# A change to a kernel

A Trainium2 kernel in raw Bass. Each change is traced through the code before it is run; then its result is given, and at the end why.

## The inputs

From the reference program:

~~~python
D_MODEL = 1024
BATCH = 1
SEQ = 512
DEPTH = 1
F32 = jnp.float32
CHUNK = 64
N_BRANCH = 4
BRANCH_WIDTH = D_MODEL
EPS = 1e-6
SSM_HEAD_DIM = 64
SSM_HEADS = BRANCH_WIDTH // SSM_HEAD_DIM
SSM_GROUPS = 4
SSM_STATE = 128
SSM_CONV = 4
SSM_XBC = BRANCH_WIDTH + 2 * SSM_GROUPS * SSM_STATE
LRU_BLOCKS = 16
LRU_BLOCK = BRANCH_WIDTH // LRU_BLOCKS
LRU_CONV = 4
LRU_C = 8.0
RET_HEADS = 8
RET_QK_DIM = 64
RET_V_DIM = BRANCH_WIDTH // RET_HEADS
RET_QK = RET_HEADS * RET_QK_DIM
ROPE_BASE = 10000.0
RWKV_HEAD = 64
RWKV_HEADS = BRANCH_WIDTH // RWKV_HEAD
RWKV_W_LORA = 64
RWKV_A_LORA = 64
RWKV_G_LORA = 128
RWKV_IN = 3 * BRANCH_WIDTH + RWKV_W_LORA + RWKV_A_LORA + RWKV_G_LORA
RWKV_LN_EPS = 64e-5
D_FF = 256 * ((8 * D_MODEL // 3 + 255) // 256)
FFN_CONV = 3
IN_SPLITS = (BRANCH_WIDTH, SSM_XBC, SSM_HEADS,
             BRANCH_WIDTH, BRANCH_WIDTH,
             RET_QK, RET_QK, BRANCH_WIDTH, BRANCH_WIDTH,
             RWKV_IN,
             N_BRANCH * D_MODEL)
def setup_inputs(seed=0):
    out = dict(first_inputs(seed))
    for name, value in second_inputs(seed + 1).items():
        if name != "x":
            out[name + "_2"] = value
    return out
def setup_inputs(seed=0):
    import zlib
    import numpy as np
    out = dict(_drawn_inputs(seed))
    spreads = {}
    factors = {'mix_norm_2': 8.0,
     'w_in_2': 5.684,
     'a_cmp_pos_k_2': 8.0,
     'a_cmp_w1_k_2': 8.0,
     'a_cmp_w2_k_2': 8.0,
     'a_cmp_pos_v_2': 8.0,
     'a_cmp_w1_v_2': 8.0,
     'a_cmp_w2_v_2': 8.0,
     'b_sinks_2': 64.0,
     'c_q_norm_2': 8.0,
     'c_w_q_up_2': 8.0,
     'c_kv_norm_2': 8.0,
     'c_w_kv_up_2': 8.0,
     'w_branch_gate_2': 8.0,
     'w_branch_a_2': 7.421,
     'w_branch_b_2': 8.0,
     'w_branch_c_2': 8.0,
     'w_out_2': 5.061,
     'ffn_norm_2': 52.82,
     'ple_norm_2': 64.0,
     'w_ple_gate_2': 39.464,
     'p_2': 8.0,
     'w_ple_proj_2': 8.0}
    for name, (base, spread) in spreads.items():
        noise = np.random.default_rng([zlib.crc32(name.encode()), seed]).standard_normal(out[name].shape)
        drawn = base * np.exp(spread * noise) if base else spread * noise
        out[name] = __import__('jax').numpy.asarray(drawn.astype(out[name].dtype))
    for name, factor in factors.items():
        out[name] = (out[name] * factor).astype(out[name].dtype)
    return out
~~~

## The kernel

This version passes the check below. Parts that the changes do not touch are left out, as marked.

~~~python
from contextlib import ExitStack
import numpy as np
import concourse.bass as bass
from concourse import mybir
F32 = mybir.dt.float32
F32R = mybir.dt.float32r
BF16 = mybir.dt.bfloat16
I32 = mybir.dt.int32
ALU = mybir.AluOpType
ACT = mybir.ActivationFunctionType
AXX = mybir.AxisListType.X
MUL, ADD, SUB, MAXOP, MINOP = ALU.mult, ALU.add, ALU.subtract, ALU.max, ALU.min
S = 512
# ... lines 14 to 96 left out
    same = (p[:, None] // 64) == (l[None, :] // 64)
# ... lines 98 to 107 left out
class Done:
    def __init__(self, nc, ctx, known):
        self.nc, self.ctx, self.known = nc, ctx, known
        self.sem, self.count, self.at = {}, {}, {}
# ... lines 112 to 114 left out
    def semaphore(self, name):
        if name not in self.sem:
            self.sem[name] = self.ctx.enter_context(self.nc.semaphore("s_%s_done" % name))
            self.count[name] = 0
        return self.sem[name]
    def up(self, name, *key, by=1):
        s = self.semaphore(name)
        self.count[name] += by
        if key:
            self.here(name, *key)
        return s, by
# ... lines 126 to 128 left out
    def due(self, e, *keys):
        need = {}
        for k in keys:
            if k is OWN:
                name, v = e, self.count[e]
            elif k is None or self.known is None:
                continue
            else:
                name, v = k[0], self.known[k]
            if v > self.passed[e].get(name, 0):
                need[name] = max(v, need.get(name, 0))
        self.passed[e].update(need)
        return [(self.semaphore(n), v) for n, v in need.items()]
class Ring:
    def __init__(self, slots, known, after=()):
        self.slots, self.after = slots, list(after)
        self.known = known
        self.n, self.held = 0, set()
        self.at, self.before, self.freed = {}, {}, {}
        self.owner = [None] * len(slots)
    def take(self, *key, hold=False):
        while self.n % len(self.slots) in self.held:
            self.n += 1
# ... lines 152 to 170 stand in the diff
class Weights:
    def __init__(self, T, raw, hi, lo, plan):
        self.T, self.raw, self.hi, self.lo = T, raw, hi, lo
        self.known, self.plan, self.place = plan, [], {}
        self.next = {"act": 0, "dve": 0}
    def take(self, key, name, idx, kt, c0=0, c1=0):
        n = len(self.plan)
# ... lines 178 to 180 left out
        assert key not in self.place, key
# ... lines 182 to 209 left out
def attention_steps(jobs):
    line, side, done = [], [], []
# ... lines 212 to 257 left out
def build(nc, T, known=None):
    with ExitStack() as ctx:
        D = Done(nc, ctx, known and known["done"])
        up, due, here = D.up, D.due, D.here
        rings = {}
        def ring(name, slots, after=()):
            rings[name] = Ring(slots, known and known["rings"][name], after)
            return rings[name]
        def ends(stage):
            return [(e, "end", stage) for e in ENGINES[:4]]
        TT, TS, STT = nc.vector.tensor_tensor, nc.vector.tensor_scalar, nc.vector.scalar_tensor_tensor
# ... lines 269 to 271 left out
        ACTV = nc.scalar.activation
        MM, TR = nc.tensor.matmul, nc.tensor.transpose
        names = []
        def sb(c, name, width, parts=128, dt=F32):
            names.append(name)
            return c.enter_context(nc.sbuf_tensor("%s_%d" % (name, len(names)), [parts, width], dt))[:, :]
        def tiles(ap, n=S):
            return [ap[:, i * n:(i + 1) * n] for i in range(ap.shape[1] // n)]
        def bc(ap, n):
            return ap.unsqueeze(2).to_broadcast([ap.shape[0], ap.shape[1], n])
        def bmid(ap, n):
            return ap.unsqueeze(1).to_broadcast([ap.shape[0], n, ap.shape[1]])
        def r3(ap, n):
# ... lines 285 to 291 stand in the diff
                    sb(ctx, "wlo", NSPL * SLOT, dt=F32R), known and known["plan"])
        with ExitStack() as c1:
            HBh, YSB, MGB, HBl = (sb(c1, n, 8 * S, dt=F32R if n[0] == "H" else F32) for n in ("HBh", "YSB", "MGB", "HBl"))
        with ExitStack() as c1:
            sb(c1, "below", 16 * S)
            ckpB = pairs(c1, "ckpB", 2)
        YS = sb(ctx, "YS", 8 * S)
        Xt, Yt = tiles(X), tiles(YS)
# ... lines 300 to 302 left out
        def C(name, a=0, b=None):
            w = dict(CONSTS)[name]
            return CT[:, CCOL[name] + a:CCOL[name] + (w if b is None else b)]
        def row(h):
            return C("ident")[:, h:h + 1].to_broadcast([128, 128])
        with ExitStack() as c1:
            with ExitStack() as c3:
                U = pairs(c3, "u", 8)
            with ExitStack() as c3:
                KR, BK = sb(c3, "KR", 8 * 1024), sb(c3, "BK", 8 * 1024)
                KR5 = KR.rearrange("p (j c s t) -> p j c s t", j=8, c=8, s=2)
# ... lines 314 to 318 left out
                with ExitStack() as c2:
# ... lines 320 to 322 left out
                    UVs = [sb(c2, "UV", 1024).rearrange("p (j i v) -> p j i v", j=8, i=2) for _ in range(2)]
                    NLr = [sb(c2, "NL", 512) for _ in range(3)]
                    NC_, Xj, P1, RS, ST, STn = (sb(c2, n, 512) for n in ("NCc", "Xj", "P1", "RSs", "ST", "STn"))
# ... lines 326 to 348 left out
                MMt, XD, XE = tiles(sb(c4, "MM", 4 * S)), sb(c4, "XD", 1024), sb(c4, "XE", 1024)
# ... lines 350 to 371 left out
        with ExitStack() as c1:
# ... lines 373 to 388 left out
            with ExitStack() as c2:
                ZC = sb(c2, "ZC", S)
                tmp2, oab = tiles(sb(c2, "tmp2", 4 * S)), tiles(sb(c2, "oab", 2 * S))
                with ExitStack() as c3:
# ... lines 393 to 401 left out
                    ptA = tiles(sb(c3, "ptb", 3 * S))
# ... lines 403 to 406 left out
                with ExitStack() as c3:
                    QALL, KALL = sb(c3, "QALL", 8 * S), sb(c3, "KALL", 8 * S)
                    QH, KH = tiles(QALL), tiles(KALL)
                    CV = sb(c3, "CV", 2048).rearrange("p (c n) -> p c n", c=4)
                    ckpx = [ckpA, ckpB]
                    pbL, ptL = tmp2[0:3], tiles(sb(c3, "ptl", 2 * S)) + tmp2[3:4]
                    smL = [sb(c3, "sml%d" % i, 24) for i in range(3)]
                op = pairs(c2, "op", 12)
            with ExitStack() as c2:
                tmp3, ACCt, tsq = tiles(sb(c2, "tmp3", 6 * S)), sb(c2, "ACCt", S), tiles(sb(c2, "tsq", 2 * S))
                act2 = pairs(c2, "act2", 11)
                PLE = sb(c2, "ple", 2 * S)
        def lo_key(tag, j):
# ... lines 420 to 425 stand in the diff
        KBx = [YS[:, 0:1088], YSB[:, 0:1088]]
        KB4x = [x[:, 0:1024].rearrange("p (l g n) -> p l g n", l=16, g=2) for x in KBx]
        TBx, OCx = [m[0:4] for m in Mx], [m[0:4] for m in Mx]
        mp2x = [Hx[1], Hx[0]]
        ZCx = [m[4:8] + [ZC] for m in Mx]
        def late_norm(tag, w, outs, sq):
            return dict(tag=tag, w=w, outs=outs, sq=sq, acc=ACCt if sq is tsq else ACCf)
        LN = {
            "ha": dict(tag="ha", w=lambda j: P("norm_mix", j), outs=U, sq=(Pp, Pi), acc=at_),
# ... lines 435 to 483 left out
        def mla_jobs(l):
# ... lines 485 to 488 left out
            return [dict(qb=qb, qs=slice(128 * qb, 128 * qb + 128), needs=needs, vneeds=[("act", "cv", st, qb)], pb=pbL, pt=ptL, key=("ml", l, qb),
                         apart=qb % 2, prior=[dict(key=("ml", l, qb - 2))] if qb > 1 else [],
# ... lines 491 to 500 left out
                        next(nxt, None)
                for _ in nxt:
                    pass
        def tensor_program(pe):
            def bank(*key, hold=False):
                b = PS.take(*key, hold=hold)
# ... lines 507 to 512 stand in the diff
                for s in due("pe", ("dve", "wlo", w)):
                    pe.wait_ge(*s)
                for k in ks or range(n):
                    x = rhs[k0 + k]
                    for s in due("pe", *hk(k0 + k)):
                        pe.wait_ge(*s)
# ... lines 519 to 540 left out
            def proj_tok(tag, name, g0, lhs, hk, cols, idx=(), beside=iter(())):
                banks = [bank(tag, c, hold=True) for c in range(4)]
# ... lines 543 to 616 left out
            def prep(c, blk):
                u = c % 2
                cols = slice(256 * blk, 256 * blk + 256)
                xi3, xj3, p13 = (r3(a[:, cols], 64) for a in (Xis[u], Xj, P1))
                nls = [r3(x[:, cols], 64) for x in NLr]
                mine = [(jj, i, lo, sl) for jj in range(4) for i, lo, sl in halves]
# ... lines 623 to 634 left out
                b3 = r3(bank("bt", c, blk), 128)
                for jj in range(4):
                    ins = TR(b3[:, jj, :], BK5[:, 4 * blk + jj, c, :, :].rearrange("p s t -> p (s t)"), C("ident"))
                ins.then_inc(*up("pe", "bt", c, blk))
                b3 = r3(bank("vt", c, blk), 128)
                for jj in range(4):
                    ins = TR(b3[:, jj, :], VFt[4 * blk + jj][:, c // 2 * 128:c // 2 * 128 + 128], C("ident"))
                ins.then_inc(*up("pe", "vt", c, blk))
                b3 = r3(bank("x", c, blk, 0)[:, 0:256], 64)
                for s in due("pe", ("dve", "lvl", c, blk, 0)):
                    pe.wait_ge(*s)
                for jj, i, lo, sl in mine:
                    ins = MM(b3[sl, jj, :], nls[0][sl, jj, :], C("x0")[sl, :], start=True, stop=True)
                ins.then_inc(*up("pe", "x", c, blk, 0))
# ... lines 649 to 695 stand in the diff
                    b3 = r3(bank("S", c), 64)
                    for s in due("pe", ("act", "uv", c, 1)):
                        pe.wait_ge(*s)
                    for j, i, lo, sl in each:
                        ins = MM(b3[sl, j, :], BT[:, j, lo:lo + 64], UV[:, j, i, :], start=True, stop=True)
                    ins.then_inc(*up("pe", "S", c))
                b3 = r3(bank("O", c), 64)
                for s in due("pe", ("act", "uv", c, 1)):
                    pe.wait_ge(*s)
                for j, i, lo, sl in each:
                    ins = MM(b3[sl, j, :], UV[:, j, i, :], GT[:, j, i, 64:128], start=(j == 0), stop=(c == 0 and j == 7))
                if c:
                    for j, i, lo, sl in each:
                        ins = MM(b3[sl, j, :], st3[sl, j, :], KR5[sl, j, c, 1, :], start=False, stop=(j == 7))
# ... lines 710 to 865 left out
            def ret():
# ... lines 867 to 879 left out
                def scores(p, jb):
                    n, banks = S - 128 * jb, [bank("rs", 2 * p + i, jb) for i in range(2)]
                    for s in due("pe", ("dve", "rope", "rqk", 7)):
                        pe.wait_ge(*s)
                    for i, lo, sl in halves:
                        MM(banks[i][:, 0:n], RK[p][sl, 128 * jb:128 * jb + 128], RQ[p][sl, 128 * jb:S], start=True,
                           stop=True).then_inc(*up("pe", "rs", 2 * p + i, jb))
# ... lines 887 to 1074 left out
            def attend(l, jobs, side):
                banks, over = {}, []
# ... lines 1077 to 1232 left out
        def scalar_program(act):
            def load(dst, name, src, *key):
                act.dma_start(dst, src).then_inc(*up(name, "ld", *key, by=16))
            def split_hi(n):
                for need in due("act", ("wr%d" % (n % NRAW), n), ("pe", "w", n - NSPL) if n >= NSPL else None):
                    act.wait_ge(*need)
                ACTV(W.pair_of(n)[0], W.raw_of(n), ACT.Copy).then_inc(*up("act", "whi", n))
# ... lines 1240 to 1242 left out
            def evac(key, dst, fn, mark, rows=128, cols=S, **kw):
                for need in due("act", ("pe", *key)):
                    act.wait_ge(*need)
                ACTV(dst, PS.of(*key)[0:rows, 0:cols], fn, **kw).then_inc(*up("act", *mark))
                PS.free(key, ("act", *mark))
            def rw():
# ... lines 1249 to 1255 left out
                for j in range(8):
                    for need in due("act", ("x%d" % (j // 2), "ld")):
                        act.wait_ge(*need)
                    ACTV(U[j][0], Xt[j], ACT.Identity, bias=ZERO, scale=ha["w"](j)).then_inc(*up("act", "hi", "ha", j))
# ... lines 1260 to 1273 left out
                def shift(i, mu, out):
                    for need in due("act", ("pe", "rw", i), ("dve", "rr", i) if i < EARLY else None):
                        act.wait_ge(*need)
                    ACTV(out, PS.of("rw", i), ACT.Identity, bias=ZERO,
                         scale=DP[:, mu:mu + 1]).then_inc(*up("act", "sh", i))
# ... lines 1279 to 1286 left out
                def square_kk(j):
                    for need in due("act", ("dve", "sh", 2 + j), ("pe", "kk", j - 2) if j >= 2 else None):
                        act.wait_ge(*need)
                    ACTV((rec, Lc)[j % 2], Xt[j], ACT.Square, scale=P("rwkv_k_k", j)).then_inc(*up("act", "kk", j))
                for j in range(8):
# ... lines 1292 to 1295 left out
                    ACTV(Ha[j][0], Yt[4 + j % 3], ACT.Copy).then_inc(*up("act", "hi", "hb", j))
# ... lines 1297 to 1306 left out
                ACTV(BSR[0:16, :], Pp[0:16, :], ACT.Copy).then_inc(*up("act", "rnh"))
                def first_kr(j):
                    for need in due("act", ("dve", "kn", j)):
                        act.wait_ge(*need)
                    ACTV(KR5[:, j, :, 0, 0], r3(rec, 64)[:, :, 0], ACT.Copy).then_inc(*up("act", "kr", j))
                for j in range(8):
# ... lines 1313 to 1324 left out
                    ACTV(km, at_, ACT.Identity, bias=DP[:, 42 + j:43 + j],
                         scale=P("rwkv_k_a", j)).then_inc(*up("act", "ka", j))
# ... lines 1327 to 1330 left out
                    ACTV(Pp, Lc, ACT.Exp, scale=-KAPPA).then_inc(*up("act", "pp", j))
                    for need in due("act", OWN):
                        act.wait_ge(*need)
                    ACTV(PC3[:, j, :], r3(Pp, 64)[:, :, 63], ACT.Copy).then_inc(*up("act", "pc", j))
                    ACTV(Pi, Lc, ACT.Exp, scale=KAPPA).then_inc(*up("act", "pi", j))
# ... lines 1336 to 1339 left out
            def prep(c, blk):
                cols, js = slice(256 * blk, 256 * blk + 256), slice(4 * blk, 4 * blk + 4)
                BT, UV = BTs[c % 2], UVs[c % 2]
                if c == 0 and blk == 1:
                    for need in due("act", ("pe", "rk", 7)):
                        act.wait_ge(*need)
                    ACTV(BSR[0:16, :], PL[0:16, :], ACT.Copy).then_inc(*up("act", "bsh"))
# ... lines 1347 to 1349 left out
                for i, lo, sl in halves:
# ... lines 1351 to 1353 left out
                    ACTV(r3(NC_[:, cols], 64)[sl, :, :], r3(PS.of(*key), 128)[bl, :, 0:64],
                         ACT.Copy).then_inc(*up("act", "nc", c, blk, i))
# ... lines 1356 to 1358 left out
                ACTV(BT[:, js, :], r3(PS.of("bt", c, blk), 128), ACT.Copy).then_inc(*up("act", "bt", c, blk))
                PS.free(("bt", c, blk), ("act", "bt", c, blk))
                b3, th = r3(PS.of("vt", c, blk), 128), slice(64 * (c % 2), 64 * (c % 2) + 64)
                for need in due("act", ("pe", "vt", c, blk)):
                    act.wait_ge(*need)
                for i, lo, sl in halves:
                    ACTV(UV[sl, js, i, :], b3[th, :, lo:lo + 64], ACT.Copy).then_inc(*up("act", "vt", c, blk, i))
                PS.free(("vt", c, blk), ("act", "vt", c, blk, 1))
                yield
                yield
# ... lines 1369 to 1387 stand in the diff
                    act.wait_ge(*need)
                ACTV(o3[:, :, c * 64:(c + 1) * 64], r3(PS.of("O", c), 64), ACT.Copy).then_inc(*up("act", "o", c))
                PS.free(("O", c), ("act", "o", c))
            def post():
                for need in due("act", *ends("ch")):
                    act.wait_ge(*need)
                load(G2, "g2", T["g2"])
                def hn_hi(j):
                    for need in due("act", ("dve", "sc", "hn", j)):
                        act.wait_ge(*need)
                    ACTV(H[j][0], rtmp[j % 4], ACT.Copy).then_inc(*up("act", "hi", "hn", j))
# ... lines 1399 to 1406 left out
                ACTV(sqt[0][0:16, :], PL[0:16, :], ACT.Sqrt, bias=LNEPS[0:16], scale=1.0 / 64).then_inc(*up("act", "vr"))
# ... lines 1408 to 1411 left out
                ACTV(BSR[0:16, :], sqt[0][0:16, :], ACT.Copy).then_inc(*up("act", "vrh"))
                here("act", "end", "po")
            def merge(m, before):
# ... lines 1415 to 1424 left out
                for j in range(8):
                    for need in due("act", ("dve", *result(m, j))):
                        act.wait_ge(*need)
                    if m:
                        ACTV(yp[j][0], Yt[j], ACT.Copy).then_inc(*up("act", "hi", st, j))
                    else:
                        ACTV(yp[j][0], Yt[j], ACT.Identity, bias=ZERO,
                             scale=P("ssm_norm", j)).then_inc(*up("act", "hi", st, j))
# ... lines 1433 to 1453 left out
                for j in range(8):
# ... lines 1455 to 1460 left out
                    if m == 2:
                        for need in due("act", ("dve", "mt", st, j)):
                            act.wait_ge(*need)
                        ACTV(mp[j][0], Mt[j], ACT.Copy).then_inc(*up("act", "hi", "wo", j))
                here("act", "end", st)
            def softplus(x, tmp4, tag):
# ... lines 1467 to 1470 left out
                ACTV(e, e, ACT.Exp, scale=-1.0).then_inc(*up("act", "spe", tag))
# ... lines 1472 to 1474 left out
            def mamba():
# ... lines 1476 to 1486 left out
                for j in range(16):
# ... lines 1488 to 1491 left out
                    ACTV(out, PS.of("mam", j), ACT.Identity, bias=P("ssm_conv_b", j),
                         scale=P("ssm_conv_w", 48 + j)).then_inc(*up("act", "cv", "mam", j))
# ... lines 1494 to 1500 left out
                for c in range(4):
# ... lines 1502 to 1519 left out
                    for j in range(8):
                        ins = ACTV(xs3[:, j, 128 * c:128 * c + 128], xs3[:, j, 128 * c:128 * c + 128], ACT.Copy,
                                   scale=P("ssm_d", j))
                    ins.then_inc(*up("act", "dx", c))
                here("act", "end", "ms")
            def lru():
# ... lines 1526 to 1530 left out
                for j in range(8):
# ... lines 1532 to 1536 left out
                    ACTV(xc[j], PS.of("lx", j), ACT.Identity, bias=P("lru_conv_b", j),
                         scale=P("lru_conv_w", 24 + j)).then_inc(*up("act", "cv", "lx", j))
# ... lines 1539 to 1545 left out
                for j in range(8):
                    for need in due("act", ("act", "ra", j)):
                        act.wait_ge(*need)
                    ACTV(lt[j], ra[j], ACT.Tanh, scale=LP[:, 8 + j:9 + j]).then_inc(*up("act", "lt", j))
                    for need in due("act", OWN):
                        act.wait_ge(*need)
                    ACTV(ra[j], ra[j], ACT.Exp, scale=LP[:, j:j + 1]).then_inc(*up("act", "la", j))
# ... lines 1553 to 1567 left out
            def ret():
# ... lines 1569 to 1581 left out
                for h in range(8):
# ... lines 1583 to 1585 left out
                    ACTV(Yt[h], PS.of("ry", h), ACT.Copy).then_inc(*up("act", "ry", h))
                    PS.free(("ry", h), ("act", "ry", h))
                here("act", "end", "rs")
                for j in range(8):
                    hi("rg", j)
                    evac(("rg", j), RG[j], ACT.Silu, ("rg", j))
                    if j == 0:
                        for need in due("act", ("pe", "rsq", 7), ("dve", "vr1")):
                            act.wait_ge(*need)
                        ACTV(VRr[0:16, :], PL[0:16, :], ACT.Sqrt, bias=EPSC[0:16], scale=1.0 / 128).then_inc(*up("act", "rvr"))
                    if j == 1:
                        for need in due("act", ("dve", "rvr")):
                            act.wait_ge(*need)
                        ACTV(VR2[0:16, :], VRr[0:16, :], ACT.Copy).then_inc(*up("act", "rvh"))
                here("act", "end", "rt")
            def into(nm, j, x):
# ... lines 1602 to 1604 left out
                if tag == "z0":
                    ACTV(sq[2 + j % 2], Xt[j], ACT.Square, scale=P("norm_final", j)).then_inc(*up("act", "sq2", tag, j))
                ACTV(sq[j % 2], Xt[j], ACT.Square).then_inc(*up("act", "sq", tag, j))
                if nm["w"]:
                    ACTV(nm["outs"][j][0], Xt[j], ACT.Identity, bias=ZERO, scale=nm["w"](j)).then_inc(*up("act", "hi", tag, j))
# ... lines 1610 to 1629 left out
            def ffn(st, dst, here_nm, nm, beside):
                for half in range(2):
                    for i in range(22):
# ... lines 1633 to 1640 left out
                        if st == "ff":
# ... lines 1642 to 1649 left out
                            ACTV(s, PS.of(*key), ACT.Identity, bias=P("ffn_conv_b", c),
                                 scale=P("ffn_conv_w", 88 + c)).then_inc(*up("act", "cv", *key))
# ... lines 1652 to 1666 left out
            def half_hi(st, half, dst, k, q):
# ... lines 1668 to 1670 left out
                ACTV(dst[k][0], s, ACT.Copy).then_inc(*up("act", "hi", (st, half), k))
            def rope_tables():
                for _ in range(2):
                    yield
                for i in range(2):
# ... lines 1676 to 1684 left out
                    ACTV(cos, ang[2], ACT.Sin, scale=-1.0, bias=HP).then_inc(*up("act", "cos", i))
            def compress(l):
                def block(n):
                    for need in due("act", ("dve", "kbs", l, n)):
                        act.wait_ge(*need)
                    ACTV(KBp[0], KBx[l], ACT.Copy).then_inc(*up("act", "kb", l, n))
# ... lines 1691 to 1706 left out
            def z_proj(l, before):
# ... lines 1708 to 1728 left out
                for kg in range(4):
# ... lines 1730 to 1734 left out
                    if kg == 1:
                        for need in due("act", ("pe", "nr", l), ("dve", "rt", l)):
                            act.wait_ge(*need)
                        ACTV(r3(RTC, 16)[:, :, 1:3], r3(PS.of("nr", l)[:, 0:8], 2), ACT.Sqrt, bias=EPSC,
                             scale=1.0 / 256).then_inc(*up("act", "nr", l))
                        PS.free(("nr", l), ("act", "nr", l))
                for c in range(4):
# ... lines 1742 to 1746 left out
                    ACTV(VG[:, c, 128:152], b[:, 384:408], ACT.Sigmoid, scale=r).then_inc(*up("act", "zt", l, c))
# ... lines 1748 to 1751 left out
            def attend(l, jobs, side):
                for what, *x in attention_steps(jobs):
# ... lines 1754 to 1767 left out
                    elif what == "second" and x[2] % 2 == 0:
# ... lines 1769 to 1772 left out
                        ACTV(job["pt"][i % 3][:, 0:nk], PS.of("pt", *key)[:, 0:nk],
                             ACT.Copy).then_inc(*up("act", "pc", *key))
# ... lines 1775 to 1786 left out
            def latent_hi(tag, k, out, x):
                ACTV(out[0], x, ACT.Copy).then_inc(*up("act", "hi", tag, k))
            def nsa(l):
                for need in due("act", ("dve", "rope", "z%d" % l, 13), ("dve", "kcm", l, 1)):
                    act.wait_ge(*need)
                def side(name, step):
# ... lines 1793 to 1797 left out
                    elif kind == "cmp" and step == 3:
                        for need in due("act", ("pe", "c2", l, qb)):
                            act.wait_ge(*need)
                        ACTV(cmA[qb % 2], PS.of("c2", l, qb)[:, 0:256], ACT.Copy).then_inc(*up("act", "cmt", l, qb))
# ... lines 1802 to 1810 left out
            def mla(l):
                st = "la%d" % l
                ZC = ZCx[l]
                def both(key, dst, j, scale):
# ... lines 1815 to 1817 left out
                    ACTV(dst[2 * j + 1][64:128, :], PS.of(*key)[64:128, :], ACT.Copy,
                         scale=scale).then_inc(*up("act", "up", *key))
# ... lines 1820 to 1847 left out
            def branches(l):
# ... lines 1849 to 1851 left out
                for k, x in enumerate(Yx[l] + OCx[l]):
                    ACTV(op[k][0], x, ACT.Copy).then_inc(*up("act", "hi", st, k))
                for j in range(8):
                    for m in range(3):
                        n = 3 * j + m
                        hi(st, "g", j, m)
                        if j and m == 1:
                            for need in due("act", ("dve", "mt", st, 3 * j - 1)):
                                act.wait_ge(*need)
                            ACTV(mp2x[l][j - 1][0], Mx[l][j - 1], ACT.Copy).then_inc(*up("act", "hi", "mp%d" % l, j - 1))
# ... lines 1862 to 1866 left out
            def out_proj(l):
                for need in due("act", ("dve", "mt", "br%d" % l, 23)):
                    act.wait_ge(*need)
                ACTV(mp2x[l][7][0], Mx[l][7], ACT.Copy).then_inc(*up("act", "hi", "mp%d" % l, 7))
                residual("wo%d" % l, LN["ff%d" % l])
            def ple(l):
# ... lines 1873 to 1876 left out
                for k in range(2):
                    ACTV(act2[k][0], PLE[:, k * S:k * S + S], ACT.Copy).then_inc(*up("act", "hi", "ple%d" % l, k))
# ... lines 1879 to 1917 left out
        def vector_program(dve):
            def weight_lo(n):
# ... lines 1920 to 1922 left out
                TT(l, W.raw_of(n), h.bitcast(F32), SUB).then_inc(*up("dve", "wlo", n))
# ... lines 1924 to 1926 left out
            def split_lo(src, pair, hi_key, key):
                for need in due("dve", hi_key):
                    dve.wait_ge(*need)
                TT(pair[1], src, pair[0].bitcast(F32), SUB).then_inc(*up(*key))
# ... lines 1931 to 1964 left out
            def rope(tag, j, b, dst, cos, sin, t2, cp):
# ... lines 1966 to 1969 left out
                TT(s2, PS.of(*b), sin, MUL).then_inc(*up("dve", "rs", tag, j))
# ... lines 1971 to 1982 left out
            def rw():
# ... lines 1984 to 1997 left out
                for j in range(8):
                    for need in due("dve", ("act", "hi", "ha", j)):
                        dve.wait_ge(*need)
                    STT(U[j][1], Xt[j], ha["w"](j), U[j][0].bitcast(F32), MUL, SUB).then_inc(*up("dve", "lo", "ha", j))
# ... lines 2002 to 2061 left out
                TT(BSR[32:48, :], Pp[0:16, :], BSF[0:16, :], SUB).then_inc(*up("dve", "rn"))
# ... lines 2063 to 2097 left out
            def prep(c, blk):
                u = c % 2
                cols, js = slice(256 * blk, 256 * blk + 256), slice(4 * blk, 4 * blk + 4)
                Xib, Xjb = Xis[u][:, cols], Xj[:, cols]
                xi3, xj3, nl3 = (r3(a, 64) for a in (Xib, Xjb, NLr[0][:, cols]))
                for need in due("dve", ("pe", "p", c - 1, blk, 3) if c else None, ("pe", "O", c - 2) if c >= 2 else None):
                    dve.wait_ge(*need)
                for i, l_, sl in halves:
                    bl = slice(64 - l_, 128 - l_)
                    for need in due("dve", ("pe", "gram", c, blk, i)):
                        dve.wait_ge(*need)
                    ins = TT(nl3[sl, :, :], r3(PS.of("gram", c, blk, i), 128)[bl, :, 0:64], bmid(C("lvl")[bl, 0:64], 4), MUL)
                ins.then_inc(*up("dve", "lvl", c, blk, 0))
                for i, l_, sl in halves:
                    TT(GTs[u][:, js, i, :], r3(PS.of("gram", c, blk, i), 128), bmid(C("rw_mask"), 4),
                       MUL).then_inc(*up("dve", "gt", c, blk, i))
                if c == 0 and blk == 1:
                    for need in due("dve", ("act", "bsh")):
                        dve.wait_ge(*need)
                    TT(BSR[32:48, :], PL[0:16, :], BSF[0:16, :], SUB).then_inc(*up("dve", "bs"))
                yield
# ... lines 2119 to 2125 stand in the diff
                   SUB).then_inc(*up("dve", "xj", c, blk, 0))
                PS.free(("x", c, blk, 0), ("dve", "xj", c, blk, 0))
                yield
                for l in range(1, 6):
                    yield
# ... lines 2131 to 2137 stand in the diff
                    TT(Xib, Xib, PS.of("x", c, blk, l)[:, 0:256], SUB).then_inc(*up("dve", "xi", c, blk, l))
                    PS.free(("x", c, blk, l), ("dve", "xi", c, blk, l))
                    yield
            def seq(c):
                yield
                yield
# ... lines 2144 to 2158 left out
            def post():
# ... lines 2160 to 2192 left out
                TT(BSR[32:48, :], sqt[0][0:16, :], BSF[0:16, :], SUB).then_inc(*up("dve", "vr"))
# ... lines 2194 to 2212 left out
            def result_lo(m, j):
# ... lines 2214 to 2216 left out
                else:
                    for need in due("dve", ("act", "hi", "m0", j)):
                        dve.wait_ge(*need)
                    STT(yp[j][1], Yt[j], P("ssm_norm", j), yp[j][0].bitcast(F32), MUL, SUB).then_inc(*up(*key))
# ... lines 2221 to 2261 left out
            def mamba():
# ... lines 2263 to 2288 left out
                for c in range(4):
# ... lines 2290 to 2298 left out
                    TT(r3(CB, 128), r3(PS.of("cb", c), 128), bmid(C("causal01"), 4), MUL).then_inc(*up("dve", "cb", c))
# ... lines 2300 to 2305 left out
                    for g in range(4):
                        b3, M = r3(PS.of("seg", c, g), 128), MMt[g]
                        for need in due("dve", ("pe", "seg", c, g), ("pe", "yd", c - 1, g // 2) if c else None):
                            dve.wait_ge(*need)
                        VCP(lastb[:, c, 4 * g:4 * g + 4], b3[:, :, 127]).then_inc(*up("dve"))
                        TT(r3(M, 128), b3, bc(acT[:, c, 4 * g:4 * g + 4], 128), SUB).then_inc(*up("dve", "sub", c, g))
# ... lines 2312 to 2320 left out
                    TT(dte[:, c, :], lastb[:, c, :], acT[:, c, :], SUB).then_inc(*up("dve", "dte", c))
# ... lines 2322 to 2420 left out
            def ret():
# ... lines 2422 to 2476 left out
                for j in range(8):
# ... lines 2478 to 2482 left out
                    if j == 1:
                        for need in due("dve", ("act", "rvh")):
                            dve.wait_ge(*need)
                        TT(VR2[32:48, :], VRr[0:16, :], VR2.bitcast(F32)[0:16, :], SUB).then_inc(*up("dve", "rvl"))
# ... lines 2487 to 2491 left out
            def tally(nm, j):
# ... lines 2493 to 2500 left out
                if nm["w"]:
# ... lines 2502 to 2504 left out
                    STT(lo_, Xt[j], nm["w"](j), hi.bitcast(F32), MUL, SUB).then_inc(*up("dve", "lo", tag, j))
# ... lines 2506 to 2648 left out
            def compress(l):
                def block(n):
# ... lines 2651 to 2653 left out
                    for half in range(2):
                        for g in range(2):
                            sl = slice(64 * g, 64 * g + 64)
# ... lines 2657 to 2764 left out
            def attend(l, jobs, side):
                for what, *x in attention_steps(jobs):
# ... lines 2767 to 2790 left out
                    elif what == "end":
# ... lines 2792 to 2814 left out
                        else:
                            name = ("out", l, qb, "b" if key[0] == "sw" else "c")
                            prior = ("out", l, qb - 1, "b") if key[0] == "sw" else ("out", l, qb - 2, "c")
# ... lines 2818 to 2976 left out
        def gpsimd_program(pool):
# ... lines 2978 to 2982 left out
            def prep(c, blk):
                cols = slice(256 * blk, 256 * blk + 256)
# ... lines 2985 to 3067 left out
        return dict(done=D.at, rings={n: (r.at, r.freed) for n, r in rings.items()}, plan=W.plan)
# ... lines 3069 to 3079 left out
def layout(inp):
# ... lines 3081 to 3083 left out
    cols = []
# ... lines 3085 to 3091 left out
        elif name in ("ssm_dt_bias", "ssm_a_log"):
# ... lines 3093 to 3117 left out
    up = [t for j in range(22) for t in (22 + j, j)]
# ... lines 3119 to 3162 left out
def kernel(**inputs):
# ... lines 3164 to 3167 left out
    known = build(nc, declare(nc, arrays))
# ... lines 3169 to 3173 left out
~~~

## The check

Each version is built for the chip and then run in the instruction-level simulator with its race detector on. The run must end, and the outputs must be finite and agree with the reference within bounds. A version can fail by a data race, a semaphore race, a deadlock, NaN or inf, wrong values, a read of memory that it has not written, or a refusal by the build. The simulator fills memory that was never written with NaN and refuses most reads of bytes that still belong to an earlier tile. The race detector takes semaphore waits and drains, with what follows from them, as order. Queue order serves between TensorE's matmuls and transposes, except in the row-tile case below; on another engine it does not order a compute instruction's write after an earlier compute instruction's read, whatever the distance. It also counts as data races, when nothing orders them, two engines on one PSUM bank and 32-partition quadrant, reads included; two matmuls from different row tiles of one tiling mode into one bank and quadrant; and two Pool instructions in which different Q7 cores both read or both write the same 16 partitions, the cores being counted from each operand's start partition. A wait on an engine's compute instruction covers its earlier compute instructions. Most reads of SBUF or PSUM bytes last written under another tensor's name are refused, padding included.

## Change 1, to the kernel above

~~~diff
--- before.py
+++ after.py
@@ -152,19 +152,32 @@
         i = self.n % len(self.slots)
         self.n += 1
         assert key not in self.at, key
-        self.at[key], self.before[key], self.owner[i] = i, self.owner[i], key
+        self.at[key], self.before[key], self.owner[i] = i, [self.owner[i]], key
         if hold:
             self.held.add(i)
         return self.slots[i]
+    def take_two(self, *key):
+        n = len(self.slots)
+        while self.n % n % 2 or self.n % n == n - 1 or {self.n % n, self.n % n + 1} & self.held:
+            self.n += 1
+        i = self.n % n
+        self.n += 2
+        assert key not in self.at, key
+        self.at[key], self.before[key] = i, self.owner[i:i + 2]
+        self.owner[i:i + 2] = [key, key]
+        return self.slots[i:i + 2]
     def let(self, *key):
         self.held.discard(self.at[key])
     def of(self, *key):
         return self.slots[self.at.get(key, 0) if self.known is None else self.known[0][key]]
     def prior(self, *key):
-        k = self.before[key]
-        if k is None:
-            return self.after
-        return [] if self.known is None else self.known[1][k]
+        done = []
+        for k in self.before[key]:
+            if k is None:
+                done += self.after
+            elif self.known is not None:
+                done += self.known[1][k]
+        return done
     def free(self, key, *done):
         assert key not in self.freed, key
         self.freed[key] = done
@@ -285,7 +298,13 @@
             return ap.rearrange("p (a b) -> p a b", b=n)
         def pairs(c, name, n):
             return list(zip(tiles(sb(c, name + "h", n * S, dt=F32R)), tiles(sb(c, name + "l", n * S, dt=F32R))))
-        PS = ring("ps", [ctx.enter_context(nc.psum_tensor("ps%d" % i, [128, S], F32))[:, :] for i in range(7)])
+        PSW = [ctx.enter_context(nc.psum_tensor("ps%d" % i, [128, 2 * S if i < 3 else S], F32))[:, :] for i in range(4)]
+        PS = ring("ps", [b for w in PSW for b in tiles(w)])
+        def two(key, n):
+            w = PSW[PS.at.get(key, 0) // 2 if known is None else known["rings"]["ps"][0][key] // 2]
+            return w.rearrange("p (e n) -> p e n", e=2)[:, :, 0:64 * n].rearrange("p e (a t) -> p e a t", a=n)
+        def by_two(ap):
+            return ap.rearrange("p (a e) t -> p e a t", e=2)
         PL = ctx.enter_context(nc.psum_tensor("psl", [128, S], F32))[:, :]
         PT, CT, DP, X = sb(ctx, "PT", NPAR), sb(ctx, "CT", NCON), sb(ctx, "DP", 76), sb(ctx, "X", 8 * S)
         W = Weights(T, sb(ctx, "wraw", NRAW * SLOT), sb(ctx, "whi", NSPL * SLOT, dt=F32R),
@@ -420,6 +439,9 @@
             return ("pool" if j % 3 == 2 else "dve", "lo", tag, j)
         halves = [(i, 64 * i, slice(64 * i, 64 * i + 64)) for i in range(2)]
         each = [(j, i, lo, sl) for j in range(8) for i, lo, sl in halves]
+        def turned(j, lo):
+            lo = 64 - lo if j % 2 else lo
+            return slice(lo, lo + 64)
         o3 = YS.rearrange("p (j t) -> p j t", j=8)
         xw, rt, rec, Lc, Pp, Pi, at_, km = Yt
         Hx, Yx, Mx = [H, list(zip(tiles(HBh), tiles(HBl)))], [Yt, tiles(YSB)], [Mt, tiles(MGB)]
@@ -507,6 +529,11 @@
                 for s in due("pe", *PS.prior(*key)):
                     pe.wait_ge(*s)
                 return b
+            def two_banks(*key):
+                banks = [r3(b, 64) for b in PS.take_two(*key)]
+                for s in due("pe", *PS.prior(*key)):
+                    pe.wait_ge(*s)
+                return banks
             def proj(b, key, w, rhs, hk, c0=0, m=128, start=True, stop=True, k0=0, ks=None):
                 hi, lo = W.views(w)
                 n = hi.shape[1]
@@ -649,47 +676,52 @@
                 yield
                 yield
                 for l in range(1, 6):
-                    b3 = r3(bank("p", c, blk, l)[:, 0:256], 64)
+                    bb = two_banks("p", c, blk, l)
                     for s in due("pe", ("dve", "xj", c, blk, l - 1), ("pool", "lvl", c, blk, l)):
                         pe.wait_ge(*s)
                     for jj, i, lo, sl in mine:
-                        ins = MM(b3[sl, jj, :], nls[l % 3][sl, jj, :], xj3[sl, jj, :], start=True, stop=True)
+                        ins = MM(bb[jj % 2][turned(jj, lo), jj // 2, :], nls[l % 3][sl, jj, :], xj3[sl, jj, :],
+                                 start=True, stop=True)
                     ins.then_inc(*up("pe", "p", c, blk, l))
                     yield
-                    b3 = r3(bank("x", c, blk, l)[:, 0:256], 64)
                     for s in due("pe", ("act", "p1", c, blk, l), ("dve", "xi", c, blk, l - 1)):
                         pe.wait_ge(*s)
+                    if l < 5:
+                        bb = two_banks("y", c, blk, l)
+                        for jj, i, lo, sl in mine:
+                            tl = turned(jj, lo)
+                            ins = MM(bb[jj % 2][sl, jj // 2, :], xi3[tl, jj, :], p13[tl, jj, :], start=True, stop=True)
+                        ins.then_inc(*up("pe", "y", c, blk, l))
+                    b3 = r3(bank("x", c, blk, l)[:, 0:256], 64)
                     for jj, i, lo, sl in mine:
-                        ins = MM(b3[sl, jj, :], p13[sl, jj, :], xi3[sl, jj, :], start=True, stop=True)
+                        tl = turned(jj, lo)
+                        ins = MM(b3[tl, jj, :], p13[tl, jj, :], xi3[tl, jj, :], start=True, stop=True)
                     ins.then_inc(*up("pe", "x", c, blk, l))
-                    if l < 5:
-                        b3 = r3(bank("y", c, blk, l)[:, 0:256], 64)
-                        for jj, i, lo, sl in mine:
-                            ins = MM(b3[sl, jj, :], xi3[sl, jj, :], p13[sl, jj, :], start=True, stop=True)
-                        ins.then_inc(*up("pe", "y", c, blk, l))
                     yield
             def seq(c):
                 u = c % 2
                 GT, BT, UV = GTs[u], BTs[u], UVs[u]
                 xi3, rs3, st3 = r3(Xis[u], 64), r3(RS, 64), r3(ST, 64)
-                b3 = r3(bank("R", c), 64)
+                bb = two_banks("R", c)
                 for blk in range(2):
                     for s in due("pe", ("dve", "gt", c, blk, 1), ("act", "vt", c, blk, 1), ("act", "bt", c, blk),
                                  ("dve", "xi", c, blk, 5), ("dve", "st", c - 1) if c else None):
                         pe.wait_ge(*s)
                 for j, i, lo, sl in each:
-                    ins = MM(b3[sl, j, :], GT[sl, j, i, 0:64], UV[sl, j, i, :], start=(j == 0), stop=(c == 0 and j == 7))
+                    ins = MM(bb[j % 2][turned(j, lo), j // 2, :], GT[sl, j, i, 0:64], UV[sl, j, i, :], start=(j < 2),
+                             stop=(c == 0 and j > 5))
                 if c:
                     for j, i, lo, sl in each:
-                        ins = MM(b3[sl, j, :], KR5[sl, j, c, 0, :], st3[sl, j, :], start=False, stop=(j == 7))
+                        ins = MM(bb[j % 2][turned(j, lo), j // 2, :], KR5[sl, j, c, 0, :], st3[sl, j, :], start=False,
+                                 stop=(j > 5))
                 ins.then_inc(*up("pe", "R", c))
                 yield
-                b3 = r3(bank("U", c), 64)
+                bb = two_banks("U", c)
                 for s in due("pe", ("act", "rs", c)):
                     pe.wait_ge(*s)
                 for j, i, lo, sl in each:
-                    ul = slice(64 - lo, 128 - lo)
-                    ins = MM(b3[ul, j, :], xi3[sl, j, :], rs3[sl, j, :], start=True, stop=True)
+                    ul, tl = slice(64 - lo, 128 - lo), turned(j, lo)
+                    ins = MM(bb[j % 2][ul, j // 2, :], xi3[tl, j, :], rs3[tl, j, :], start=True, stop=True)
                 ins.then_inc(*up("pe", "U", c))
                 yield
                 if c < 7:
@@ -1369,19 +1401,22 @@
                 for l in range(1, 6):
                     for need in due("act", ("pe", "p", c, blk, l)):
                         act.wait_ge(*need)
-                    ACTV(P1[:, cols], PS.of("p", c, blk, l)[:, 0:256], ACT.Copy).then_inc(*up("act", "p1", c, blk, l))
+                    ACTV(by_two(r3(P1[:, cols], 64)), two(("p", c, blk, l), 2), ACT.Copy).then_inc(*up("act", "p1", c, blk, l))
                     PS.free(("p", c, blk, l), ("act", "p1", c, blk, l))
                     yield
                     yield
             def seq(c):
-                evac(("R", c), RS, ACT.Copy, ("rs", c))
+                for need in due("act", ("pe", "R", c)):
+                    act.wait_ge(*need)
+                ACTV(by_two(r3(RS, 64)), two(("R", c), 4), ACT.Copy).then_inc(*up("act", "rs", c))
+                PS.free(("R", c), ("act", "rs", c))
                 yield
-                b3 = r3(PS.of("U", c), 64)
+                b4 = two(("U", c), 4)
                 for need in due("act", ("pe", "U", c)):
                     act.wait_ge(*need)
                 for i, lo, sl in halves:
                     ul = slice(64 - lo, 128 - lo)
-                    ACTV(UVs[c % 2][ul, :, i, :], b3[ul, :, :], ACT.Copy, scale=-1.0).then_inc(*up("act", "uv", c, i))
+                    ACTV(by_two(UVs[c % 2][:, :, i, :])[ul], b4[ul], ACT.Copy, scale=-1.0).then_inc(*up("act", "uv", c, i))
                 PS.free(("U", c), ("act", "uv", c, 1))
                 yield
                 for need in due("act", ("pe", "O", c)):
@@ -2119,7 +2154,10 @@
                 yield
                 for need in due("dve", ("dve", "lvl", c, blk, 0)):
                     dve.wait_ge(*need)
-                TT(xi3, bmid(C("x0"), 4), nl3, SUB).then_inc(*up("dve", "xi", c, blk, 0))
+                TT(xi3[:, 0::2, :], bmid(C("x0"), 2), nl3[:, 0::2, :], SUB)
+                for i, l_, sl in halves:
+                    ins = TT(xi3[turned(1, l_), 1::2, :], bmid(C("x0")[sl, :], 2), nl3[sl, 1::2, :], SUB)
+                ins.then_inc(*up("dve", "xi", c, blk, 0))
                 for need in due("dve", ("pe", "x", c, blk, 0), ("pe", "p", c - 1, blk, 5) if c else None):
                     dve.wait_ge(*need)
                 TT(xj3, bmid(C("x0"), 4), r3(PS.of("x", c, blk, 0)[:, 0:256], 64),
@@ -2131,7 +2169,7 @@
                     if l < 5:
                         for need in due("dve", ("pe", "y", c, blk, l), ("dve", "xj", c, blk, l - 1)):
                             dve.wait_ge(*need)
-                        TT(Xjb, Xjb, PS.of("y", c, blk, l)[:, 0:256], SUB).then_inc(*up("dve", "xj", c, blk, l))
+                        TT(by_two(xj3), by_two(xj3), two(("y", c, blk, l), 2), SUB).then_inc(*up("dve", "xj", c, blk, l))
                         PS.free(("y", c, blk, l), ("dve", "xj", c, blk, l))
                     for need in due("dve", ("pe", "x", c, blk, l), ("dve", "xi", c, blk, l - 1)):
                         dve.wait_ge(*need)
~~~

### Trace

1. The hunks in order.
- `Ring`: `before` becomes a list of owners; `take_two` hands out an even-aligned slot pair; `prior` joins the release keys of all owners.
- `PSW`: three [128, 1024] fp32 PSUM tensors and one [128, 512], cut into the same seven `ps` slots; `two` and `by_two` are views.
- `turned(j, lo)`: the other 64-partition half for odd `j`.
- `two_banks`: pair take plus waits.
- PE `prep`/`seq`: `p`, `y`, `R`, `U` go to bank pairs; `x` stays in one bank; `y` is now issued before `x`.
- ACT: `p1`, `rs`, `uv` evacuate through `two`.
- DVE: initial `xi` becomes three subtractions; the `xj` update reads a pair.

2. Ring arithmetic. The loop `self.n % n % 2 or self.n % n == n - 1` with n = 7 admits i in {0, 2, 4}. From n = 0: pair 0-1, then n = 2. A `take` gets 2, n = 3; the next pair skips 3 and gets 4-5, n = 6; a `take` gets 6, n = 7; the next pair is 0-1. A pair request at n = 6 goes to n = 7, slot 0. Does a skipped slot lose its owner? `owner` is written only for slots handed out, so a later taker still waits on the old owner. Both entries get `[key, key]`, so a single `take` of either half finds the pair's key and waits on its `free`. `known[0][key]` holds i, and `// 2` gives 0, 1 or 2: always a wide tensor. On the first build `PS.at.get(key, 0) // 2` is also 0 to 2. `held` cannot trap the loop in the chunk phase as printed: no `hold=True` there.

3. PSUM space: 3 × 4096 + 2048 = 14336 bytes per partition, plus `psl` 2048 = 16384, exactly the eight banks, as before. Each matmul writes a 512-column view, hence one bank.

4. Shapes. `two(key, 2)`: [128, 1024] to [128, 2, 512], columns 0:128, to [128, 2, 2, 64]. `by_two(r3(P1[:, cols], 64))`: [128, 4, 64] to [128, 2, 2, 64], index (e, a) meaning jj = 2a + e. The matmul writes bank `jj % 2`, column block `jj // 2`: the same map. For n = 4, j = 5 is bank 1, block 2, and RS block 5 is e = 1, a = 2. Agreed. `UVs[..][:, :, i, :]` has j stride 128, so splitting j gives e stride 128 and a stride 256.
Are three free dims legal for DVE and ACT? The Trainium skill's Vector page on scalar operands calls the tensor_tensor layout three 3-D patterns, and the SBUF page keeps partitions outside the step/count pairs, in a channel count. The DVE operand uses (e, a, t), three pairs. ACT copies use the same number. Reading two banks in one instruction is stated as allowed by the advanced-details page. Only one DVE input is in PSUM.

5. Row tiles, `p`: jj = 0: row half 0 to partitions 0-63 of bank 0, half 1 to 64-127. jj = 1: half 0 to 64-127 of bank 1, half 1 to 0-63. jj = 2 repeats bank 0, jj = 3 bank 1. Does one bank quadrant see two row tiles? Bank 0 is always straight and bank 1 always crossed, so no.
`y`: operands at `tl`, output at `sl`. Even: straight. Odd: row half `64 - lo` to `lo`, crossed, bank 1 only.
`x`: row `tl` to output `tl`, straight, one bank for all jj.
`R`: both GT and KR5 products use row `sl` and `turned(j, lo)`, so the second pass repeats the first pass's mapping.
`U`: even j: row lo to 64 - lo, crossed, bank 0. Odd j: row 64 - lo to 64 - lo, straight, bank 1. Consistent in each bank.

6. Values in `prep`. Does each factor sit where its partner expects it? Odd jj: `xi` at the other half, xj and nl straight. `p` = nl.T xj placed turned; the full-partition copy keeps P1 turned. `x` = P1.T xi with both at `tl`, output `tl`, subtracted from Xi across all partitions: turned minus turned. `y` = xi.T P1 with output `sl`, subtracted from straight xj. All l from 1 to 5 do the same, except that l = 5 has no `y`, and DVE's `if l < 5` agrees. The level-0 `x` product remains straight and feeds straight xj.

7. Initial `xi`: even blocks as before; odd blocks write `xi3[turned(1, l_), 1::2, :]` from `C("x0")[sl, :]` and `nl3[sl, 1::2, :]`. l_ = 0 writes 64-127 from 0-63, l_ = 64 the reverse: all four blocks on 128 partitions are written, and no byte twice. Both SBUF inputs start in the same quadrant, so the VectorE cross-quadrant hang does not arise. Output at another start has a precedent in mechanism: `nl3[sl]` is produced from PSUM `[bl]`. Only the last instruction increments; a wait on it covers the two before. nl3 is complete after the wait on `("dve", "lvl", c, blk, 0)`, incremented by the second half. Old readers of this Xi half-buffer are at chunk c-2; DVE waits on `("pe", "O", c - 2)`, issued after `U` of c-2.

8. Values in `seq`. R is turned for odd j, RS copies it, and `U` multiplies `xi3[tl]` by `rs3[tl]`, both turned; output `ul` is the same partition half as before. `uv` copies partitions `ul` of both banks into `UV[ul, :, i, :]`, so `S` and `O` see the old layout.

9. Accumulation flags of `R`. Could a second start erase part of a bank? j = 0 starts both halves of bank 0, j = 1 both halves of bank 1. The PSUM page clears bits per bank and written quadrants, so two halves of one bank do not clear each other. j = 2..7 have start false on clear bits and overwrite their own columns; for c > 0 the KR5 pass adds. Stop on j = 6 closes bank 0 and on j = 7 bank 1; for c = 0 that is in the first pass. All columns 0:256 in both banks on 128 partitions are written before `rs` reads them.

10. Order of `y` before `x`. DVE takes xj first on `("pe", "y", ...)`, so it may write Xj while PE runs `x`; `x` reads P1 and Xi only. Xj's reader `p` precedes `y`. DVE writes Xi after `("pe", "x", ...)`, and `y`, the other reader of Xi, is earlier on PE and covered by that wait. P1 is rewritten by ACT after `("pe", "p", ..., l+1)`, later than `x` and `y` of l. RS is rewritten after `R` of c, later than `U` of c-1. DVE reading the `y` pair while PE writes the `x` bank uses different slots.

11. Can bank pressure deadlock? With both blocks interleaved, one round may take `y` 2, `x` 1, `y` 2, `x` 1: from slot 0 these are 0-1, 2, 4-5, 6. The following `p` at 0-1 waits for DVE's xj of block 0, which needs only the earlier `y`. `p` pairs are released by ACT's `p1`, which needs `p` alone. The slowest release is level-0 `x`, one yield later in DVE: xj 0 needs `x` 0, already issued, and the DVE items before it need `gram`. DVE `seq` begins with two bare yields, so DVE does not need `R` first. `U` needs `rs`, and its pair waits on earlier products. No printed wait points from a release to a later PE take. The generator driver is in omitted lines, so this closes only for the yields printed.

12. Remaining places. The ACT `evac` of `R` is replaced by wait, copy, increment under the same mark, then `PS.free`; one release per key is kept. `p`, `y` and `U` also keep a single `free`. `nls[0]` rewriting is in omitted Pool lines; the new reads of it precede xj 0, which every `p` of that chunk awaits.

13. Weighing. No fault survives. The riskiest access is the crossed output in the second bank; `bb[jj % 2][turned(jj, lo), jj // 2, :]` closes it, since odd blocks alone use that bank and each quadrant there meets one row tile. The residual risk is the build's view of the multi-bank patterns and the unseen interleaving. The forecast is that the version passes.

Verdict before the run: it passes the check (chance of passing: 86 in 100).

### Result

The version passed the check. It also gave the right result on a Trainium2 chip.

## Why change 1 passed

A near version failed with a data race:

~~~text
PsumBankConflict: PSUM bank conflict (core 0): PE WRITE(ps6) and the earlier PE WRITE(ps6) both use PSUM bank 6, partitions 64-95, and nothing orders them: the earlier instruction is PE instruction #719 and engine PE is only synchronized with PE instructions through #701. PSUM collision: two Tensor Engine matmuls from different row tiles (stationary operands at SBUF partitions 64 and 0, tiling mode 64x64) write the same PSUM bank quadrant (partitions 64-127 and 64-127) without ordering. The PE array runs different row tiles of one tiling mode concurrently; on trn2 this is NRT error 1004 (PSUM_COLLISION) at 4 or more fp32 columns per matmul and silently wrong sums at 1-2 columns.
[cut]
~~~

From that version to this one (the hunks that bear on the fault; 5 others are left out):

~~~diff
--- before.py
+++ after.py
@@ -286,5 +299,11 @@
         def pairs(c, name, n):
             return list(zip(tiles(sb(c, name + "h", n * S, dt=F32R)), tiles(sb(c, name + "l", n * S, dt=F32R))))
-        PS = ring("ps", [ctx.enter_context(nc.psum_tensor("ps%d" % i, [128, S], F32))[:, :] for i in range(7)])
+        PSW = [ctx.enter_context(nc.psum_tensor("ps%d" % i, [128, 2 * S if i < 3 else S], F32))[:, :] for i in range(4)]
+        PS = ring("ps", [b for w in PSW for b in tiles(w)])
+        def two(key, n):
+            w = PSW[PS.at.get(key, 0) // 2 if known is None else known["rings"]["ps"][0][key] // 2]
+            return w.rearrange("p (e n) -> p e n", e=2)[:, :, 0:64 * n].rearrange("p e (a t) -> p e a t", a=n)
+        def by_two(ap):
+            return ap.rearrange("p (a e) t -> p e a t", e=2)
         PL = ctx.enter_context(nc.psum_tensor("psl", [128, S], F32))[:, :]
         PT, CT, DP, X = sb(ctx, "PT", NPAR), sb(ctx, "CT", NCON), sb(ctx, "DP", 76), sb(ctx, "X", 8 * S)
@@ -512,4 +530,9 @@
                     pe.wait_ge(*s)
                 return b
+            def two_banks(*key):
+                banks = [r3(b, 64) for b in PS.take_two(*key)]
+                for s in due("pe", *PS.prior(*key)):
+                    pe.wait_ge(*s)
+                return banks
             def proj(b, key, w, rhs, hk, c0=0, m=128, start=True, stop=True, k0=0, ks=None):
                 hi, lo = W.views(w)
@@ -654,24 +677,25 @@
                 yield
                 for l in range(1, 6):
-                    b3 = r3(bank("p", c, blk, l)[:, 0:256], 64)
+                    bb = two_banks("p", c, blk, l)
                     for s in due("pe", ("dve", "xj", c, blk, l - 1), ("pool", "lvl", c, blk, l)):
                         pe.wait_ge(*s)
                     for jj, i, lo, sl in mine:
-                        ins = MM(b3[turned(jj, lo), jj, :], nls[l % 3][sl, jj, :], xj3[sl, jj, :], start=True, stop=True)
+                        ins = MM(bb[jj % 2][turned(jj, lo), jj // 2, :], nls[l % 3][sl, jj, :], xj3[sl, jj, :],
+                                 start=True, stop=True)
                     ins.then_inc(*up("pe", "p", c, blk, l))
                     yield
-                    b3 = r3(bank("x", c, blk, l)[:, 0:256], 64)
                     for s in due("pe", ("act", "p1", c, blk, l), ("dve", "xi", c, blk, l - 1)):
                         pe.wait_ge(*s)
+                    if l < 5:
+                        bb = two_banks("y", c, blk, l)
+                        for jj, i, lo, sl in mine:
+                            tl = turned(jj, lo)
+                            ins = MM(bb[jj % 2][sl, jj // 2, :], xi3[tl, jj, :], p13[tl, jj, :], start=True, stop=True)
+                        ins.then_inc(*up("pe", "y", c, blk, l))
+                    b3 = r3(bank("x", c, blk, l)[:, 0:256], 64)
                     for jj, i, lo, sl in mine:
                         tl = turned(jj, lo)
                         ins = MM(b3[tl, jj, :], p13[tl, jj, :], xi3[tl, jj, :], start=True, stop=True)
                     ins.then_inc(*up("pe", "x", c, blk, l))
-                    if l < 5:
-                        b3 = r3(bank("y", c, blk, l)[:, 0:256], 64)
-                        for jj, i, lo, sl in mine:
-                            tl = turned(jj, lo)
-                            ins = MM(b3[sl, jj, :], xi3[tl, jj, :], p13[tl, jj, :], start=True, stop=True)
-                        ins.then_inc(*up("pe", "y", c, blk, l))
                     yield
             def seq(c):
@@ -679,23 +703,24 @@
                 GT, BT, UV = GTs[u], BTs[u], UVs[u]
                 xi3, rs3, st3 = r3(Xis[u], 64), r3(RS, 64), r3(ST, 64)
-                b3 = r3(bank("R", c), 64)
+                bb = two_banks("R", c)
                 for blk in range(2):
                     for s in due("pe", ("dve", "gt", c, blk, 1), ("act", "vt", c, blk, 1), ("act", "bt", c, blk),
                                  ("dve", "xi", c, blk, 5), ("dve", "st", c - 1) if c else None):
                         pe.wait_ge(*s)
-                for j, i, lo, sl in crossed:
-                    ins = MM(b3[turned(j, lo), j, :], GT[sl, j, i, 0:64], UV[sl, j, i, :], start=(j == 0),
-                             stop=(c == 0 and j == 7))
+                for j, i, lo, sl in each:
+                    ins = MM(bb[j % 2][turned(j, lo), j // 2, :], GT[sl, j, i, 0:64], UV[sl, j, i, :], start=(j < 2),
+                             stop=(c == 0 and j > 5))
                 if c:
-                    for j, i, lo, sl in crossed:
-                        ins = MM(b3[turned(j, lo), j, :], KR5[sl, j, c, 0, :], st3[sl, j, :], start=False, stop=(j == 7))
+                    for j, i, lo, sl in each:
+                        ins = MM(bb[j % 2][turned(j, lo), j // 2, :], KR5[sl, j, c, 0, :], st3[sl, j, :], start=False,
+                                 stop=(j > 5))
                 ins.then_inc(*up("pe", "R", c))
                 yield
-                b3 = r3(bank("U", c), 64)
+                bb = two_banks("U", c)
                 for s in due("pe", ("act", "rs", c)):
                     pe.wait_ge(*s)
                 for j, i, lo, sl in each:
                     ul, tl = slice(64 - lo, 128 - lo), turned(j, lo)
-                    ins = MM(b3[ul, j, :], xi3[tl, j, :], rs3[tl, j, :], start=True, stop=True)
+                    ins = MM(bb[j % 2][ul, j // 2, :], xi3[tl, j, :], rs3[tl, j, :], start=True, stop=True)
                 ins.then_inc(*up("pe", "U", c))
                 yield
~~~

The place most likely to break is a PSUM bank receiving matmuls from both row tiles. The change turns odd blocks, so in `p` the pair `jj` = 0, `i` = 1 (rows 64-127 to partitions 64-127) and `jj` = 1, `i` = 0 (rows 0-63 to partitions 64-127) run next to each other. What keeps it right is `bb[jj % 2][turned(jj, lo), jj // 2, :]`: even blocks, straight, use one bank; odd blocks, crossed, use the other. `y` and `R` split the same way; `U` also splits even and odd blocks, but there the even blocks are the crossed ones. `x` needs one bank only, since it reads and writes half `tl`.

The near version kept `b3[turned(jj, lo), jj, :]` in one bank. Its message fits: stationary operands at 64 and 0, both writing 64-127 of bank 6, with no sync between. The likely pair is the one above, in `p`; the message names only ids. Its `R` follows an order `crossed` whose definition is not printed; no order alone removes the clash there, since even `j` with `i` = 1 and odd `j` with `i` = 0 still write partitions 64-127 of one bank from rows 64-127 and 0-63 with no wait between (the message does not reach `R`).

The rule, that queue order does not serve across different row tiles of one tiling mode in one bank and quadrant, comes from the check's text and the message. The Trainium skill's PSUM page agrees and reports error 1004 on trn2.

The trace in hindsight. The forecast was right. Step 5 decided it, by tabulating row half, output half and bank for `p`, `y`, `x`, `R` and `U`; steps 6 and 8 closed the turned layout's values and step 9 the start flags of the two `R` banks. Step 11 rested on the left-out generator driver, and step 12 on the omitted Pool lines that rewrite `nls[0]`. The result settles both for this build, along with the build's acceptance of the two-bank patterns in step 4; the chip run gave the right result too.

To carry over. When a change moves matmul outputs to another partition half, list for each PSUM bank and quadrant the row tile of every matmul that writes it without a wait between, and keep straight and crossed products in different banks.
